# A change to a kernel

A Trainium2 kernel in Tile. Each change is traced through the code before it is run; then its result is given, and at the end why.

## The inputs

From the reference program:

~~~python
D_MODEL = 1024
BATCH = 1
SEQ = 512
DEPTH = 2
N_MIXERS = 2
N_DIFF_LAYERS = (DEPTH + 1) // 2
N_SWA_LAYERS = DEPTH // 2
DIFF_HEADS = 8
DIFF_HEAD_DIM = D_MODEL // DIFF_HEADS // 2
DIFF_Q_BLOCK = 128
SWA_Q_HEADS = 16
SWA_KV_HEADS = 4
SWA_GROUP = SWA_Q_HEADS // SWA_KV_HEADS
SWA_HEAD_DIM = D_MODEL // SWA_Q_HEADS
WINDOW = 128
SWA_BLOCK = WINDOW
ROPE_DIM = 64
ROPE_THETA = 10000.0
D_FF = 2816
CONV_WIDTH = 3
PLE_DIM = 256
EPS = 1e-6
DEPTH_2 = 1
CONV_CH = D_MODEL // 2
CONV_WIDTH_2 = 31
N_HEADS = 8
HEAD_DIM = 64
ATTN_WIDTH = N_HEADS * HEAD_DIM
D_FF_2 = ((8 * D_MODEL // 3 + 255) // 256) * 256
Q_BLOCK = 128
COL_SIZES = (2 * CONV_CH,
             ATTN_WIDTH,
             ATTN_WIDTH,
             ATTN_WIDTH,
             N_HEADS,
             D_MODEL,
             D_MODEL)
IN_COLS = sum(COL_SIZES)
COL_SPLITS = tuple(int(s) for s in np.cumsum(COL_SIZES)[:-1])
_drawn_inputs = setup_inputs
def setup_inputs(seed=0):
    out = dict(first_inputs(seed))
    for name, value in second_inputs(seed + 1).items():
        if name != "x":
            out[name + "_2"] = value
    return out
def setup_inputs(seed=0):
    import zlib
    import numpy as np
    out = dict(_drawn_inputs(seed))
    spreads = {}
    factors = {'ple_norm': 5.292,
     'swa_sinks': 8.0,
     'ffn_conv_b': 3.106,
     'g_mix_2': 5.589,
     'b_dw_2': 4.161,
     'g_conv_ln_2': 22.287,
     'b_conv_ln_2': 23.206,
     'g_q_2': 8.0,
     'g_k_2': 8.0,
     'g_ffn_2': 10.949}
    for name, (base, spread) in spreads.items():
        noise = np.random.default_rng([zlib.crc32(name.encode()), seed]).standard_normal(out[name].shape)
        drawn = base * np.exp(spread * noise) if base else spread * noise
        out[name] = __import__('jax').numpy.asarray(drawn.astype(out[name].dtype))
    for name, factor in factors.items():
        out[name] = (out[name] * factor).astype(out[name].dtype)
    return out
~~~

## The kernel

This version passes the check below. Parts that the changes do not touch are left out, as marked.

~~~python
import math
from collections import deque
from contextlib import ExitStack
from itertools import chain, cycle, islice
import numpy as np
import concourse.bass as bass
import concourse.tile as tile
from concourse import mybir
F32 = mybir.dt.float32
F32R = mybir.dt.float32r
I32 = mybir.dt.int32
AF = mybir.ActivationFunctionType
ALU = mybir.AluOpType
AX = mybir.AxisListType
PSUM = bass.MemoryType.PSUM
P = 128
D = 1024
T = 512
KD = D // P
DFF = 2816
NF = DFF // P
FCH = (11, 11)
ACC = 2
SC = 3
EPS = 1e-6
# ... lines 26 to 51 left out
def build(tc, nc, a, out, stop=99, dbg=None):
    c = Ctx()
    es = ExitStack()
    cp = es.enter_context(tc.tile_pool(name="cp", bufs=1))
    hp = es.enter_context(tc.tile_pool(name="hp", bufs=1))
    wp = es.enter_context(tc.tile_pool(name="wp", bufs=3))
    xp = es.enter_context(tc.tile_pool(name="xp", bufs=16))
    fp = es.enter_context(tc.tile_pool(name="fp", bufs=3))
    sm = es.enter_context(tc.tile_pool(name="sm", bufs=4))
    acc = es.enter_context(tc.tile_pool(name="acc", bufs=ACC, space=PSUM))
    att = es.enter_context(tc.tile_pool(name="att", bufs=2, space=PSUM))
    V, S, G, TE, Q = nc.vector, nc.scalar, nc.gpsimd, nc.tensor, nc.sync
    sp = cp.tile([P, _SPW], F32, name="sp")
    cn = cp.tile([P, 641], F32, name="cn")
    onesf = cp.tile([P, P], F32, name="onesf")
    onesr = cp.tile([P, P], F32R, name="onesr")
    epsc = cp.tile([P, 1], F32, name="epsc")
    Q.dma_start(out=sp, in_=a["sp"])
    Q.dma_start(out=cn, in_=a["cn"])
# ... lines 71 to 77 left out
    def spc(name, i=0, n=1):
        o, w = _SP[name]
        return sp[:, o + i : o + i + n]
    def rd(t):
        return t.bitcast(F32)
# ... lines 83 to 86 left out
    def act(**kw):
        name = SETS[kw["func"]]
        if aset["name"] != name:
            ld = S.preload_act_table_set(name)
            for u in aset["users"]:
                tc.add_manual_dep(ld.ins, u, nosync, reason="tables in order")
            aset.update(name=name, load=ld.ins.name, users=[])
        i = S.activation(**kw)
        tc.add_manual_dep(i.ins, aset["load"], nosync, reason="tables in order")
        aset["users"].append(i.ins.name)
    bg = deque()
    def bg_step(n=4):
        for _ in range(n):
            if bg:
                bg.popleft()()
    lo_eng = [V]
    def wunit(name, idx, n, c0=0):
        raw = wp.tile([P, n], F32, tag="wr", name="wr", bufs=2)
        Q.dma_start(out=raw, in_=a[name][idx][:, c0 : c0 + n])
        hi = wp.tile([P, n], F32R, tag="wh", name="wh")
        lo = wp.tile([P, n], F32R, tag="wl", name="wl")
        S.copy(out=hi, in_=raw)
        lo_eng[0].tensor_tensor(out=lo, in0=raw, in1=rd(hi), op=ALU.subtract)
        return hi, lo
    def split(hi, lo, src, scale=None):
        if scale is None:
            S.copy(out=hi, in_=src)
            V.tensor_tensor(out=lo, in0=src, in1=rd(hi), op=ALU.subtract)
        else:
            S.activation(out=hi, in_=src, func=AF.Copy, scale=scale)
            V.scalar_tensor_tensor(out=lo, in0=src, scalar=scale, in1=rd(hi), op0=ALU.mult, op1=ALU.subtract)
    def mm3(ps, L, R, start, stop):
        (lh, ll), (rh, rl) = L, R
        TE.matmul(ps, lh, rh, start=start, stop=False)
        TE.matmul(ps, lh, rl, start=False, stop=False)
        TE.matmul(ps, ll, rh, start=False, stop=stop)
    def rsqrt_small(v, n):
        y = sm.tile([P, n], F32, tag="rs_y", name="rs_y")
        V.tensor_scalar(out=y.bitcast(I32), in0=v.bitcast(I32), scalar1=-0.5, scalar2=1597463007.0, op0=ALU.mult, op1=ALU.add)
        for _ in range(3):
            t = sm.tile([P, n], F32, tag="rs_t", name="rs_t")
            V.tensor_tensor(out=t, in0=y, in1=y, op=ALU.mult)
            V.scalar_tensor_tensor(out=t, in0=t, scalar=-0.5, in1=v, op0=ALU.mult, op1=ALU.mult)
            y2 = sm.tile([P, n], F32, tag="rs_y", name="rs_y")
            V.scalar_tensor_tensor(out=y2, in0=t, scalar=1.5, in1=y, op0=ALU.add, op1=ALU.mult)
            y = y2
        return y
    def bcast_row(rt, dst):
        r2 = sm.tile([P, 2, 4], F32R, tag="r2", name="r2")
        V.tensor_copy(r2[:, 0], rt)
        V.tensor_tensor(out=r2[:, 1], in0=rt, in1=rd(r2[:, 0]), op=ALU.subtract)
        ps = att.tile([P, T], F32, tag="tp", name="ps_bc")
        for z in range(2):
            dg = fp.tile([P, 4, P], F32R, tag="C", name="dg")
            V.tensor_tensor(
                out=dg,
                in0=ident[:, None, :].to_broadcast([P, 4, P]),
                in1=rd(r2[:, z])[:, :, None].to_broadcast([P, 4, P]),
                op=ALU.mult,
            )
            TE.matmul(ps, onesr, dg.rearrange("p a b -> p (a b)"), start=z == 0, stop=z == 1)
        S.copy(out=dst, in_=ps)
    def token_mean(ss, dst, scale, eps=EPS):
        ps = att.tile([P, 4], F32, tag="tp", name="ps_tm")
        for t in range(4):
            TE.matmul(ps[:, t : t + 1], ss[:, t * P : (t + 1) * P], onesf[:, 0:1], start=True, stop=True)
        V.tensor_scalar(out=dst, in0=ps, scalar1=scale, scalar2=eps, op0=ALU.mult, op1=ALU.add)
# ... lines 154 to 158 left out
        Q.dma_start(out=h[k], in_=a["x"][:, k * T : (k + 1) * T])
    class Quads:
        def __init__(self):
            self.t = []
        def __getitem__(self, k):
            if k // 4 == len(self.t):
                self.t.append([xp.tile([P, 4, T], F32R, tag="X", name="xq", bufs=4) for _ in range(2)])
            return tuple(z[:, k % 4] for z in self.t[k // 4])
    def operand(kind):
        if kind == 1:
            return Quads()
        return [tuple(xp.tile([P, T], F32R, tag=t, name="x" + t, bufs=8) for t in ("O", "V")) for _ in range(KD)]
    class Norm:
# ... lines 172 to 174 left out
        def add(self, k):
# ... lines 176 to 178 left out
            sq = self.ss if k == 0 else fp.tile([P, T], F32, tag="C", name="sq")
# ... lines 180 to 185 left out
        def finish(self):
            v = sm.tile([P, 4], F32, tag="nv", name="nv")
            token_mean(self.ss, v, 1.0 / D)
            self.rt = rsqrt_small(v, 4)
            self.rb = sm.tile([P, T], F32, tag="rb", name="rb", bufs=2)
# ... lines 191 to 193 left out
    def wide(on):
        tags["next"] = cycle(("acc", "sc") if on else ("acc",))
    def bank(shape=(P, T)):
        t = next(tags["next"])
        return (acc if t == "acc" else att).tile(list(shape), F32, tag=t, name="ps_d", bufs=ACC if t == "acc" else SC)
    wide(True)
    def dense(name, idx, x, nk=KD):
        ps = bank()
        npc = -(-nk // KD)
        k0 = 0
        for pc in range(npc):
            n = (nk - k0 + npc - pc - 1) // (npc - pc)
            wh, wl = early.pop((name, idx), None) or wunit(name, idx, n * P, k0 * P)
            for j in range(n):
                k = k0 + j
                mm3(ps, (wh[:, j * P : (j + 1) * P], wl[:, j * P : (j + 1) * P]), x[k], k == 0, k == nk - 1)
            k0 += n
        bg_step()
        return ps
    def tok_major(name, idx, x):
        pss = [bank((P, 2, 256)) for _ in range(2)]
        ws = [wunit(name, idx + u, 1024) for u in range(2)]
        for t in range(4):
            for k in range(KD):
                xs = tuple(z[:, t * P : (t + 1) * P] for z in x[k])
                c0 = k % 4 * 256
                mm3(pss[t // 2][:, t % 2], xs, tuple(w[:, c0 : c0 + 256] for w in ws[k // 4]), k == 0, k == KD - 1)
        bg_step(8)
        return [pss[t // 2][:, t % 2] for t in range(4)]
    def evac_scaled(ps, rb, tag="A"):
        u = fp.tile([P, T], F32, tag=tag, name="u")
        V.tensor_tensor(out=u, in0=ps, in1=rb, op=ALU.mult)
        return u
# ... lines 227 to 234 left out
        pi = fp.tile([P, T], I32, tag="A", name="pi")
        Q.dma_start(out=pi, in_=a["positions"].partition_broadcast(P).rearrange("p a t -> p (a t)"))
        ang = fp.tile([P, T], F32, tag="A", name="ang")
        V.tensor_copy(ang, pi)
        V.tensor_scalar(out=ang, in0=ang, scalar1=invf, scalar2=None, op0=ALU.mult)
# ... lines 240 to 244 left out
            n = fp.tile([P, T], F32, tag="C", name="n")
# ... lines 246 to 248 left out
            r = fp.tile([P, T], F32, tag="B", name="r", bufs=4)
# ... lines 250 to 257 left out
        V.tensor_tensor(out=cs[0], in0=cosT, in1=rb, op=ALU.mult)
        V.tensor_tensor(out=cs[1], in0=sinT, in1=rb, op=ALU.mult)
# ... lines 260 to 262 left out
            t1 = fp.tile([P, T], F32, tag="A", name="t1")
            V.tensor_tensor(out=t1, in0=p0, in1=cs[0], op=ALU.mult)
            t2 = fp.tile([P, T], F32, tag="C", name="t2")
# ... lines 266 to 269 left out
    def rope_split(pool, psA, psB, scale=None, bufs=2):
        hl = pool.tile([P, 4, T], F32R, tag="rt", name="rt", bufs=bufs)
        for ab, t in enumerate(rope(psA, psB)):
            split(hl[:, ab], hl[:, 2 + ab], t, scale)
        return hl
    def q_stack(pool, tag, bufs, hl, j, s):
        st = pool.tile([P, T], F32R, tag=tag, name="qst", bufs=bufs)
        for b in range(2):
            Q.dma_start(out=rd(st[64 * b : 64 * b + 64]), in_=rd(hl[32 * j : 32 * j + 32, 2 * (b ^ s) : 2 * (b ^ s) + 2]))
        return st
    def k_stack(pool, tag, bufs, hl, j, s, kl):
        st = pool.tile([P, T], F32R, tag=tag, name="kst", bufs=bufs)
        for b in range(2):
            Q.dma_start(out=rd(st[64 * b : 64 * b + 64]), in_=rd(hl[32 * j : 32 * j + 32, 0:2]))
        Q.dma_start(out=rd(kl[64 * s : 64 * s + 64]), in_=rd(hl[32 * j : 32 * j + 32, 2:4]))
        return st
    def scores(ps, q, k, kl, s, qc, kc, stop=True):
# ... lines 287 to 292 stand in the diff
        ap = pes.enter_context(tc.tile_pool(name="ap0", bufs=2, reuse_waits="tile"))
        lam = sm.tile([P, 1], F32, tag="lam", name="lam", bufs=1)
        lt = sm.tile([P, 2, 64], F32, tag="lt", name="lt", bufs=1)
        lv = spc("lam", 0, 256).rearrange("p (a b d) -> p a b d", a=2, b=2)
        V.tensor_tensor(out=lt, in0=lv[:, :, 0], in1=lv[:, :, 1], op=ALU.mult)
        l2 = sm.tile([P, 2], F32, tag="l2", name="l2", bufs=1)
        V.tensor_reduce(out=l2, in_=lt, axis=AX.X, op=ALU.add)
# ... lines 300 to 306 stand in the diff
            kl = ap.tile([P, T], F32R, tag="kl", name="klo", bufs=2)
            return [k_stack(ap, "kh", 6, hl, j0 + s, s, kl) for s in range(2)], kl
        def vproj(pair):
            pss = tok_major("w_v0", pair * 2, x)
            vt = []
            for t in range(4):
                hl = xp.tile([P, 2, 256], F32R, tag="V", name="vt", bufs=8)
                split(hl[:, 0], hl[:, 1], pss[t], nm.rt[:, t : t + 1])
                vt.append(hl)
            return vt
        of = {}
        def head(hd, qs, ks, vt):
            po = att.tile([P, T], F32, tag="po", name="ps_o", bufs=1)
            at = None
            for i in range(4):
                nmx = sm.tile([P, 2], F32, tag="nmx", name="nmx")
                sums = sm.tile([P, 2], F32, tag="sums", name="sums")
                ee = []
                for s in range(2):
                    ps = att.tile([P, T], F32, tag="sc", name="ps_s", bufs=SC)
                    scores(ps, qs[s], ks[0][s], ks[1], s, slice(i * P, (i + 1) * P), slice(0, T))
                    V.tensor_reduce(out=nmx[:, s : s + 1], in_=ps, axis=AX.X, op=ALU.max, negate=True)
                    e = fp.tile([P, T], F32, tag="B", name="e", bufs=4)
# ... lines 330 to 334 left out
                S.activation(out=ee[1], in_=ee[1], func=AF.Copy, scale=rec[:, 1:2])
                V.scalar_tensor_tensor(out=ee[0], in0=ee[0], scalar=rec[:, 0:1], in1=ee[1], op0=ALU.mult, op1=ALU.subtract)
                pt = att.tile([P, 4, P], F32, tag="tp", name="ps_t")
                for kb in range(4):
                    TE.transpose(pt[:, kb], ee[0][:, kb * P : (kb + 1) * P], ident)
                if i % 2 == 0:
                    at = [ap.tile([P, 4, 256], F32R, tag="at", name="at", bufs=4) for _ in range(2)]
                qo = slice((i % 2) * P, (i % 2) * P + P)
                split(at[0][:, :, qo], at[1][:, :, qo], pt)
                if i % 2:
                    co = slice((hd % 2) * P, (hd % 2) * P + P)
                    for kb in range(4):
                        mm3(po[:, (i - 1) * P : (i + 1) * P], (vt[kb][:, 0, co], vt[kb][:, 1, co]), (at[0][:, kb], at[1][:, kb]), kb == 0, kb == 3)
                yield
            o = xp.tile([P, T], F32, tag="O", name="o", bufs=8)
            S.copy(out=o, in_=po)
# ... lines 351 to 374 stand in the diff
        def wo_part(k0, k1, m):
            ps = bank()
            wh, wl = wunit("w_o0", m, (k1 - k0) * P, k0 * P)
            for k in range(k0, k1):
                c0 = (k - k0) * P
                mm3(ps, (wh[:, c0 : c0 + P], wl[:, c0 : c0 + P]), ox[k], k == k0, k == k1 - 1)
            V.tensor_tensor(out=h[m], in0=h[m], in1=ps, op=ALU.add)
        pq, pk, vts, qs, ks = {}, {}, {}, {}, {}
        def proj(g, w):
            pa = dense("w_qk0", g * 4 + w * 2, x)
            yield
            pb = dense("w_qk0", g * 4 + w * 2 + 1, x)
            (pk if w else pq)[g] = rope_split(ap, pa, pb, None if w else 0.125)
            yield
        def stacks(g):
            for j in range(2):
# ... lines 391 to 411 left out
        fill = {hd: [] for hd in range(8)}
# ... lines 413 to 419 left out
        for hd in range(8):
            fl = chain(*fill[hd])
# ... lines 422 to 436 left out
        cs[:] = [cosT, sinT]
        for m in range(KD):
            wo_part(6, 8, m)
            nxt.add(m)
        nxt.finish()
    def swa(nm, nxt):
        x = nm.x
        pes = ExitStack()
        ap = pes.enter_context(tc.tile_pool(name="ap1", bufs=1, reuse_waits="tile"))
        hl = rope_split(ap, dense("w_qk1", 8, x), dense("w_qk1", 9, x), None, 1)
        kls = [ap.tile([P, T], F32R, tag="kl", name="klo", bufs=2) for _ in range(2)]
        ks = [k_stack(ap, "kh", 4, hl, j, j % 2, kls[j // 2]) for j in range(4)]
        ox = Quads()
        qs = {}
        def qproj(hk):
            pa = dense("w_qk1", 2 * hk, x)
# ... lines 453 to 459 stand in the diff
            vt = []
            for t in range(4):
                hl = [ap.tile([P, 256], F32R, tag="v", name="v1", bufs=8) for _ in range(2)]
                split(hl[0], hl[1], pss[t], nm.rt[:, t : t + 1])
                vt.append(hl)
            return vt
        def block(hk, n):
            lo_k, hi_k = max(n - 1, 0), min(n + 2, 4)
            w = (hi_k - lo_k) * P
            mo = (lo_k - (n - 1)) * P
            m4 = sm.tile([P, 4], F32, tag="m4", name="m4")
            s4 = sm.tile([P, 4], F32, tag="s4", name="s4")
            n4 = sm.tile([P, 4], F32, tag="n4", name="n4")
            e4 = sm.tile([P, 4], F32, tag="e4", name="e4")
            ee = []
            for g in range(4):
                ps = att.tile([P, 384], F32, tag="sc", name="ps_s", bufs=SC)
                scores(ps[:, :w], qs[hk][g], ks[hk], kls[hk // 2], hk % 2, slice(n * P, (n + 1) * P), slice(lo_k * P, hi_k * P))
                e = (ap if n % 2 else fp).tile([P, 384], F32, tag="e" if n % 2 else "B", name="e", bufs=4)
                V.tensor_tensor_reduce(
                    out=e[:, :w], in0=ps[:, :w], in1=mask[:, mo : mo + w], scale=1.0,
                    scalar=spc("sinks", 4 * hk + g), op0=ALU.add, op1=ALU.max, accum_out=m4[:, g : g + 1],
                )
                ee.append(e)
            V.tensor_scalar(out=n4, in0=m4, scalar1=-1.0, scalar2=None, op0=ALU.mult)
            V.tensor_tensor(out=e4, in0=spc("sinks", 4 * hk, 4), in1=m4, op=ALU.subtract)
            act(out=e4, in_=e4, func=AF.Exp)
            for g in range(4):
                act(out=ee[g][:, :w], in_=ee[g][:, :w], func=AF.Exp, bias=n4[:, g : g + 1], scale=1.0, accum_out=s4[:, g : g + 1])
            V.tensor_tensor(out=s4, in0=s4, in1=e4, op=ALU.add)
# ... lines 490 to 496 stand in the diff
                pt = att.tile([P, T], F32, tag="tp", name="ps_t")
                for g in range(4):
                    TE.transpose(pt[:, g * P : (g + 1) * P], ee[g][:, b * P : (b + 1) * P], ident)
                ah = tuple(ap.tile([P, T], F32R, tag="at", name="at", bufs=4) for _ in range(2))
                split(*ah, pt)
                at.append(ah)
            po = att.tile([64, T], F32, tag="po", name="ps_o", bufs=1)
            for b, ah in enumerate(at):
                vb = tuple(z[:, hk * 64 : hk * 64 + 64] for z in vt[lo_k + b])
                mm3(po, vb, ah, b == 0, b == len(at) - 1)
            par = slice((hk % 2) * 64, (hk % 2) * 64 + 64)
            ox[hk // 2 * 4]
            oh, ol = (z[par, :, n * P : (n + 1) * P] for z in ox.t[hk // 2])
            split(oh, ol, po.rearrange("p (g q) -> p g q", g=4))
            yield
        def wo_part(hf, m):
            ps = bank()
            wh, wl = wunit("w_o1", m, 4 * P, 4 * P * hf)
# ... lines 515 to 520 left out
        for _ in qproj(0):
            pass
        vt = vproj()
        wide(False)
        lo_eng[0] = G
        fill = chain(*(qproj(hk) for hk in range(1, 4)), *(wo_first(m) for m in range(KD)))
        steps = [block(hk, n) for hk in range(4) for n in range(4)]
        late = None
        for i, st in enumerate(steps):
# ... lines 530 to 532 left out
            late = st
# ... lines 534 to 536 left out
        for _ in fill:
# ... lines 538 to 545 left out
    def ffn(nm, up, down, nxt, conv=None, final=None):
        pes = ExitStack()
        gp = pes.enter_context(tc.tile_pool(name="gp", bufs=2, reuse_waits="tile"))
# ... lines 549 to 553 left out
            t = fp.tile([P, T], F32, tag="B", name="t", bufs=4)
# ... lines 555 to 559 left out
        for ch, nf in enumerate(FCH):
            gx = []
            for f in range(f0, f0 + nf):
# ... lines 563 to 566 left out
                hi = gp.tile([P, T], F32R, tag="g", name="gh", bufs=2 * max(FCH))
                lo = gp.tile([P, T], F32R, tag="g", name="gl", bufs=2 * max(FCH))
# ... lines 569 to 582 left out
    def ple(l, nm, nxt):
        pes = ExitStack()
        pp = pes.enter_context(tc.tile_pool(name="pp", bufs=1, reuse_waits="tile"))
        pr = pp.tile([P, 2, T], F32, name="pr")
        Q.dma_start(out=pr.rearrange("p a t -> p (a t)"), in_=a["p"][l])
# ... lines 588 to 591 left out
        for u in range(2):
            raw = pp.tile([P, 2, T], F32, name=f"ppw{u}")
            Q.dma_start(out=raw.rearrange("p a t -> p (a t)"), in_=a["w_pp"][2 * l + u])
            wh = pp.tile([P, 2, T], F32R, name=f"ppwh{u}")
            wl = pp.tile([P, 2, T], F32R, name=f"ppwl{u}")
            split(wh, wl, raw)
            wpr.append((wh, wl))
        for m in range(KD):
            ps = dense(f"w_pg{l}", m, nm.x)
            wh, wl = wpr[m // 4]
# ... lines 602 to 614 left out
    class MixNorm:
# ... lines 616 to 620 left out
        def add(self, k):
# ... lines 622 to 624 left out
            for ss, g in zip(self.ss, (1.0, spc("fin", k))):
                if k == 0:
                    S.activation(out=ss, in_=h[k], func=AF.Square, scale=g)
                else:
                    sq = fp.tile([P, T], F32, tag="C", name="sq")
                    S.activation(out=sq, in_=h[k], func=AF.Square, scale=g)
                    G.tensor_tensor(out=ss, in0=ss, in1=sq, op=ALU.add)
        def finish(self):
            v = sm.tile([P, 4], F32, tag="nv", name="nv")
# ... lines 634 to 637 left out
            v2 = sm.tile([P, 4], F32, tag="nv", name="nv")
            token_mean(self.ss[1], v2, 1.0 / D, 0.0)
            V.tensor_tensor(out=v2, in0=v2, in1=rf, op=ALU.mult)
            V.tensor_tensor(out=v2, in0=v2, in1=rf, op=ALU.mult)
            V.tensor_scalar(out=v2, in0=v2, scalar1=EPS, scalar2=None, op0=ALU.add)
            r2 = rsqrt_small(v2, 4)
            self.rt = sm.tile([P, 4], F32, tag="rx", name="rx", bufs=1)
            V.tensor_tensor(out=self.rt, in0=r2, in1=rf, op=ALU.mult)
            self.rb = sm.tile([P, T], F32, tag="rb", name="rb", bufs=2)
            bcast_row(self.rt, self.rb)
            rbf = sm.tile([P, T], F32, tag="rb", name="rbf", bufs=2)
            bcast_row(rf, rbf)
            for k in range(KD):
                V.scalar_tensor_tensor(out=h[k], in0=h[k], scalar=spc("fin", k), in1=rbf, op0=ALU.mult, op1=ALU.mult)
    def mix(nm, nxt):
# ... lines 653 to 670 stand in the diff
            pa = dense("w_a", 2 * m, x)
            pb = dense("w_a", 2 * m + 1, x)
            ua = evac_scaled(pa, nm.rb)
            ub = evac_scaled(pb, nm.rb)
            act(out=ub, in_=ub, func=AF.Sigmoid)
            pad = mp.tile([P, NT - 1 + T], F32, tag="cv", name="pad", bufs=8)
            G.memset(pad[:, 0 : NT - 1], 0.0)
            V.tensor_tensor(out=pad[:, NT - 1 :], in0=ua, in1=ub, op=ALU.mult)
            pads.append(pad)
        for m in range(4):
            accs.append(mp.tile([P, T], F32, tag="cv", name="cacc", bufs=8))
        def tap(m, j):
            src = pads[m][:, j : j + T]
            w = spc("dw", m * NT + j)
            if j == 0:
                V.tensor_scalar(out=accs[m], in0=src, scalar1=w, scalar2=spc("bdw", m), op0=ALU.mult, op1=ALU.add)
            elif m < 2:
                V.scalar_tensor_tensor(out=accs[m], in0=src, scalar=w, in1=accs[m], op0=ALU.mult, op1=ALU.add)
            else:
                t = fp.tile([P, T], F32, tag="C", name="tap")
                S.activation(out=t, in_=src, func=AF.Copy, scale=w)
# ... lines 692 to 773 stand in the diff
            TE.matmul(pc, sel, cl, start=False, stop=True)
            nb = fp.tile([P, T], F32, tag="A", name="nb")
            S.copy(out=nb, in_=pc)
            ee = []
# ... lines 778 to 786 stand in the diff
                e = fp.tile([P, T], F32, tag="B", name="e", bufs=4)
                V.tensor_tensor_reduce(
                    out=e[:, :wd], in0=ps[:, :wd], in1=nb[:, :wd], scale=1.0, scalar=-3.0e38,
                    op0=ALU.add, op1=ALU.max, accum_out=mx,
                )
                V.tensor_scalar(out=mx, in0=mx, scalar1=-1.0, scalar2=None, op0=ALU.mult)
                act(out=e[:, :wd], in_=e[:, :wd], func=AF.Exp, bias=mx, scale=1.0, accum_out=su)
# ... lines 794 to 882 stand in the diff
            Q.dma_start(out=out[m * P : (m + 1) * P, :], in_=h[m])
    n0 = Norm(lambda k: spc("an0", k), 1, True)
    for k in range(KD):
        load_x(k)
        if k == 3:
            early["w_qk0", 2] = wunit("w_qk0", 2, 1024)
        n0.add(k)
    rope_tables()
    n0.finish()
    rope_scaled(n0.rb)
    f0 = Norm(lambda k: spc("fn0", k), 2)
    diff_attention(n0, f0)
    if stop == 1:
        dump()
        rp_es.close()
# ... lines 898 to 946 left out
def pack(i):
# ... lines 948 to 966 left out
        for ch, nf in enumerate(FCH):
# ... lines 968 to 981 left out
    for ch, nf in enumerate(FCH):
# ... lines 983 to 985 left out
    def put(name, v):
        o, n = _SP[name]
        sp[: v.shape[0], o : o + n] = v
    for l in range(2):
        put(f"an{l}", _fm(i["attn_norm"][l]))
        put(f"fn{l}", _fm(i["ffn_norm"][l]))
        put(f"pn{l}", _fm(i["ple_norm"][l]))
        cw = i["ffn_conv_w"][l].reshape(3, 2, NF, P).transpose(3, 2, 1, 0)
        put(f"cw{l}", cw.reshape(P, -1))
        put(f"cb{l}", i["ffn_conv_b"][l].reshape(2, NF, P).transpose(2, 1, 0).reshape(P, -1))
    put("fin", _fm(i["final_norm"]))
    put("gmix", _fm(i["g_mix_2"][0]))
    put("gffn", _fm(i["g_ffn_2"][0]))
    put("lam", np.broadcast_to(i["diff_lambda"][0].reshape(1, 256), (P, 256)))
    put("subln", i["diff_subln"][0][:, None])
    put("sinks", np.broadcast_to(i["swa_sinks"][0][None], (P, 16)))
    put("dw", i["w_dw_2"][0].reshape(31, 4, P).transpose(2, 1, 0).reshape(P, -1))
    put("bdw", _fm(i["b_dw_2"][0]))
    put("lng", _fm(i["g_conv_ln_2"][0]))
# ... lines 1005 to 1011 stand in the diff
    qi, ki = np.arange(P)[:, None], np.arange(P)[None]
    cn[:, 128:256] = np.where(ki >= qi, 0.0, NEG)
    cn[:, 384:512] = np.where(ki <= qi, 0.0, NEG)
    cn[:, 512:640] = np.where(ki <= qi, 0.0, NEG)
    invf = (10000.0 ** (-np.arange(0, 64, 2, dtype=np.float64) / 64)).astype(np.float32)
    cn[:, 640] = np.tile(invf, 4)
    r["cn"] = cn
    return {k: np.ascontiguousarray(v) for k, v in r.items()}
def kernel(**inputs):
    import concourse.bacc as bacc
    from concourse.bass_utils import run_bass_kernel_spmd
    arrays = pack({k: np.asarray(v) for k, v in inputs.items()})
    nc = bacc.Bacc("TRN2", target_bir_lowering=False, num_devices=1)
    aps = {}
    for name, v in arrays.items():
# ... lines 1027 to 1032 left out
~~~

## The check

Each version is built for the chip and then run in the instruction-level simulator with its race detector on. The run must end, and the outputs must be finite and agree with the reference within bounds. A version can fail by a data race, a semaphore race, a deadlock, NaN or inf, wrong values, a read of memory that it has not written, or a refusal by the build. The simulator fills memory that was never written with NaN and refuses most reads of bytes that still belong to an earlier tile. Tile gives a tile its slot at its first write; tiles of one tag take their slots in the order in which the code first writes them, while other ready work may be reordered; a deadlock over slots is found when the kernel is built.

## Change 1, to the kernel above

~~~diff
--- before.py
+++ after.py
@@ -287,6 +287,29 @@
         hi = slice(64 * s, 64 * s + 64)
         TE.matmul(ps, q[:, qc], k[:, kc], start=True, stop=False)
         TE.matmul(ps, q[hi, qc], kl[hi, kc], start=False, stop=stop)
+    def inv_rms_factor(n):
+        return -32.0 / n
+    epsn = {}
+    for n in (64, P):
+        epsn[n] = cp.tile([P, 1], F32, name=f"eps{n}")
+        V.memset(epsn[n], n * EPS)
+    def inv_rms(u, sel, n):
+        sq = fp.tile([P, T], F32, tag="C", name="isq")
+        S.activation(out=sq, in_=u, func=AF.Square)
+        sh = fp.tile([P, T], F32R, tag="A", name="ish")
+        sl = fp.tile([P, T], F32R, tag="C", name="isl")
+        S.copy(out=sh, in_=sq)
+        G.tensor_tensor(out=sl, in0=sq, in1=rd(sh), op=ALU.subtract)
+        ps = att.tile([P, T], F32, tag="sc", name="ps_ss", bufs=SC)
+        TE.matmul(ps, sel, sh, start=True, stop=False)
+        TE.matmul(ps, sel, sl, start=False, stop=True)
+        y = fp.tile([P, T], F32, tag="C", name="iy")
+        act(out=y, in_=ps, func=AF.Ln, scale=1.0 / n, bias=epsc)
+        act(out=y, in_=y, func=AF.Exp, scale=-0.5)
+        S.activation(out=sq, in_=y, func=AF.Square, scale=0.125)
+        V.scalar_tensor_tensor(out=sq, in0=ps, scalar=epsn[n], in1=sq, op0=ALU.add, op1=ALU.mult)
+        V.scalar_tensor_tensor(out=y, in0=sq, scalar=-3.0 * n / 64, in1=y, op0=ALU.add, op1=ALU.mult)
+        return y, inv_rms_factor(n)
     def diff_attention(nm, nxt):
         x = nm.x
         pes = ExitStack()
@@ -300,7 +323,7 @@
         act(out=l2, in_=l2, func=AF.Exp)
         V.tensor_scalar(out=lam, in0=l2[:, 0:1], scalar1=l2[:, 1:2], scalar2=0.8 - 0.6 * math.exp(0.0), op0=ALU.subtract, op1=ALU.add)
         g8 = sm.tile([P, 1], F32, tag="g8", name="g8", bufs=1)
-        V.tensor_scalar(out=g8, in0=spc("subln"), scalar1=1.0 - (0.8 - 0.6 * math.exp(0.0)), scalar2=None, op0=ALU.mult)
+        V.tensor_scalar(out=g8, in0=spc("subln"), scalar1=1.0 - (0.8 - 0.6 * math.exp(0.0)), scalar2=inv_rms_factor(P), op0=ALU.mult, op1=ALU.mult)
         def q_stacks(hl, j0):
             return [q_stack(hp, "H", KD, hl, j0 + s, s) for s in range(2)]
         def k_stacks(hl, j0):
@@ -351,24 +374,8 @@
             of[hd] = o
         def head_norm(hd):
             o = of[hd]
-            sq = fp.tile([P, T], F32, tag="A", name="osq")
-            S.activation(out=sq, in_=o, func=AF.Square)
-            sh = ap.tile([P, T], F32R, tag="sqh", name="sqh", bufs=1)
-            sl_ = fp.tile([P, T], F32R, tag="C", name="sql")
-            S.copy(out=sh, in_=sq)
-            G.tensor_tensor(out=sl_, in0=sq, in1=rd(sh), op=ALU.subtract)
-            pv = att.tile([P, T], F32, tag="sc", name="ps_ss", bufs=SC)
-            TE.matmul(pv, onesr, sh, start=True, stop=False)
-            TE.matmul(pv, onesr, sl_, start=False, stop=True)
-            v = fp.tile([P, T], F32, tag="A", name="ov")
-            V.tensor_scalar(out=v, in0=pv, scalar1=1.0 / P, scalar2=EPS, op0=ALU.mult, op1=ALU.add)
-            y = fp.tile([P, T], F32, tag="C", name="oy")
-            act(out=y, in_=v, func=AF.Ln)
-            act(out=y, in_=y, func=AF.Exp, scale=-0.5)
-            S.activation(out=sq, in_=y, func=AF.Square)
-            V.scalar_tensor_tensor(out=sq, in0=sq, scalar=-0.5, in1=v, op0=ALU.mult, op1=ALU.mult)
-            V.scalar_tensor_tensor(out=y, in0=sq, scalar=1.5, in1=y, op0=ALU.add, op1=ALU.mult)
-            G.tensor_tensor(out=o, in0=o, in1=y, op=ALU.mult)
+            w, _ = inv_rms(o, onesr, P)
+            G.tensor_tensor(out=o, in0=o, in1=w, op=ALU.mult)
         ox = Quads()
         def o_split(hd):
             split(*ox[hd], of[hd], g8)
@@ -453,7 +460,7 @@
             yield
             hl = rope_split(ap, pa, dense("w_qk1", 2 * hk + 1, x), 0.125, 1)
             yield
-            qs[hk] = [q_stack(ap, "qs", 7, hl, j, hk % 2) for j in range(4)]
+            qs[hk] = [q_stack(ap, "qs", 6, hl, j, hk % 2) for j in range(4)]
             yield
         def vproj():
             pss = tok_major("w_v1", 0, x)
@@ -490,7 +497,7 @@
             r4 = sm.tile([P, 4], F32, tag="r4", name="r4")
             V.reciprocal(out=r4, in_=s4)
             for g in range(4):
-                G.tensor_scalar(out=ee[g][:, :w], in0=ee[g][:, :w], scalar1=r4[:, g : g + 1], scalar2=None, op0=ALU.mult)
+                V.tensor_scalar(out=ee[g][:, :w], in0=ee[g][:, :w], scalar1=r4[:, g : g + 1], scalar2=None, op0=ALU.mult)
             yield
             at = []
             for b in range(hi_k - lo_k):
@@ -653,18 +660,21 @@
         x = nm.x
         pes = ExitStack()
         mp = pes.enter_context(tc.tile_pool(name="mp", bufs=1, reuse_waits="tile"))
-        trir = mp.tile([P, P], F32R, name="trir")
-        idr = mp.tile([P, P], F32R, name="idr")
-        nid = mp.tile([8, 8], F32R, name="nid")
-        blkr = mp.tile([P, P], F32R, name="blkr")
+        aes = ExitStack()
+        ma = aes.enter_context(tc.tile_pool(name="ma", bufs=1, reuse_waits="tile"))
+        trir = ma.tile([P, P], F32R, name="trir")
+        idr = ma.tile([P, P], F32R, name="idr")
+        nid = ma.tile([8, 8], F32R, name="nid")
+        blkr = ma.tile([P, P], F32R, name="blkr")
         V.tensor_copy(trir, tri)
         V.tensor_copy(idr, ident)
         V.tensor_scalar(out=nid, in0=ident[0:8, 0:8], scalar1=-1.0, scalar2=None, op0=ALU.mult)
         V.memset(blkr.bitcast(I32), 0)
         V.tensor_copy(blkr[0:64, 0:64], onesf[0:64, 0:64])
         V.tensor_copy(blkr[64:128, 64:128], onesf[64:128, 64:128])
-        gq = sm.tile([P, 1], F32, tag="gq", name="gq", bufs=1)
-        V.tensor_scalar(out=gq, in0=spc("gq"), scalar1=0.125, scalar2=None, op0=ALU.mult)
+        gqk = sm.tile([P, 2], F32, tag="gqk", name="gqk", bufs=1)
+        V.tensor_scalar(out=gqk[:, 0:1], in0=spc("gq"), scalar1=0.125, scalar2=None, op0=ALU.mult)
+        V.tensor_copy(gqk[:, 1:2], spc("gk"))
         NT = 31
         pads, accs = [], []
         for m in range(4):
@@ -692,82 +702,65 @@
                 G.tensor_tensor(out=accs[m], in0=accs[m], in1=t, op=ALU.add)
         for m0 in range(2):
             for j in range(NT):
-                bg.append(lambda m=m0, j=j: tap(m, j))
-                bg.append(lambda m=m0 + 2, j=j: tap(m, j))
-        vq = Quads()
-        vt = [vq[t] for t in range(4)]
-        for hf in range(2):
-            pss = tok_major("w_v2", 2 * hf, x)
-            cols = slice(256 * hf, 256 * hf + 256)
-            for t in range(4):
-                split(vt[t][0][:, cols], vt[t][1][:, cols], pss[t], nm.rt[:, t : t + 1])
+                bg.append(lambda m=m0, j=j: (tap(m, j), tap(m + 2, j)))
         psf = bank((8, T))
         wh, wl = wunit("w_f", 0, 64)
         for k in range(KD):
             mm3(psf, (wh[:, k * 8 : k * 8 + 8], wl[:, k * 8 : k * 8 + 8]), x[k], k == 0, k == KD - 1)
         lg = fp.tile([8, T], F32, tag="A", name="lg")
         V.tensor_tensor(out=lg, in0=psf, in1=nm.rb[0:8, :], op=ALU.mult)
-        V.tensor_scalar(out=lg, in0=lg, scalar1=spc("bf")[0:8, :], scalar2=None, op0=ALU.add)
-        y = fp.tile([8, T], F32, tag="B", name="fy", bufs=4)
-        V.scalar_tensor_tensor(out=y, in0=lg, scalar=-1.0, in1=lg, op0=ALU.mult, op1=ALU.min)
+        fq, y, z, w = (sm.tile([P, 32], F32, tag="f" + n, name="f" + n, bufs=1) for n in "qyzw")
+        Q.dma_start(out=fq, in_=lg.rearrange("h (c t) -> h c t", t=32))
+        V.tensor_scalar(out=fq, in0=fq, scalar1=spc("bf"), scalar2=None, op0=ALU.add)
+        V.scalar_tensor_tensor(out=y, in0=fq, scalar=-1.0, in1=fq, op0=ALU.mult, op1=ALU.min)
         act(out=y, in_=y, func=AF.Exp)
-        z = fp.tile([8, T], F32, tag="B", name="fz", bufs=4)
         V.tensor_scalar(out=z, in0=y, scalar1=2.0, scalar2=None, op0=ALU.add)
         V.reciprocal(out=z, in_=z)
         V.tensor_tensor(out=z, in0=z, in1=y, op=ALU.mult)
-        w = fp.tile([8, T], F32, tag="B", name="fw", bufs=4)
         V.tensor_tensor(out=w, in0=z, in1=z, op=ALU.mult)
         V.tensor_scalar(out=y, in0=w, scalar1=2.0 / 17.0, scalar2=2.0 / 15.0, op0=ALU.mult, op1=ALU.add)
         for n in (13, 11, 9, 7, 5, 3, 1):
             V.tensor_tensor(out=y, in0=y, in1=w, op=ALU.mult)
             V.tensor_scalar(out=y, in0=y, scalar1=2.0 / n, scalar2=None, op0=ALU.add)
         V.tensor_tensor(out=y, in0=y, in1=z, op=ALU.mult)
-        V.scalar_tensor_tensor(out=y, in0=lg, scalar=0.0, in1=y, op0=ALU.min, op1=ALU.subtract)
+        V.scalar_tensor_tensor(out=y, in0=fq, scalar=0.0, in1=y, op0=ALU.min, op1=ALU.subtract)
+        lf = fp.tile([8, T], F32, tag="A", name="lf")
+        Q.dma_start(out=lf.rearrange("h (c t) -> h c t", t=32), in_=y)
         cc = fp.tile([8, T], F32, tag="A", name="cc")
-        V.tensor_tensor_scan(out=cc, data0=y, data1=y, initial=0.0, op0=ALU.add, op1=ALU.bypass)
-        ch = mp.tile([8, T], F32R, name="ch")
-        cl = mp.tile([8, T], F32R, name="cl")
+        V.tensor_tensor_scan(out=cc, data0=lf, data1=lf, initial=0.0, op0=ALU.add, op1=ALU.bypass)
+        ch = ma.tile([8, T], F32R, name="ch")
+        cl = ma.tile([8, T], F32R, name="cl")
         split(ch, cl, cc)
-        def unit_heads(ps, g):
+        def unit_heads(ps, g, tag, bufs):
             u = evac_scaled(ps, nm.rb)
-            sq = fp.tile([P, T], F32, tag="C", name="qsq")
-            S.activation(out=sq, in_=u, func=AF.Square)
-            qs = mp.tile([P, 2, T], F32R, tag="rt", name="qsh", bufs=2)
-            S.copy(out=qs[:, 0], in_=sq)
-            G.tensor_tensor(out=qs[:, 1], in0=sq, in1=rd(qs[:, 0]), op=ALU.subtract)
-            pv = att.tile([P, T], F32, tag="sc", name="ps_ss", bufs=SC)
-            TE.matmul(pv, blkr, qs[:, 0], start=True, stop=False)
-            TE.matmul(pv, blkr, qs[:, 1], start=False, stop=True)
-            v = fp.tile([P, T], F32, tag="A", name="qv")
-            V.tensor_scalar(out=v, in0=pv, scalar1=1.0 / 64, scalar2=EPS, op0=ALU.mult, op1=ALU.add)
-            y = fp.tile([P, T], F32, tag="C", name="qy")
-            act(out=y, in_=v, func=AF.Ln)
-            act(out=y, in_=y, func=AF.Exp, scale=-0.5)
-            S.activation(out=sq, in_=y, func=AF.Square)
-            V.scalar_tensor_tensor(out=sq, in0=sq, scalar=-0.5, in1=v, op0=ALU.mult, op1=ALU.mult)
-            V.scalar_tensor_tensor(out=y, in0=sq, scalar=1.5, in1=y, op0=ALU.add, op1=ALU.mult)
-            V.tensor_tensor(out=u, in0=u, in1=y, op=ALU.mult)
-            hl = mp.tile([P, 2, T], F32R, tag="rt", name="qhl", bufs=2)
-            split(hl[:, 0], hl[:, 1], u, g)
+            w, f = inv_rms(u, blkr, 64)
+            G.tensor_tensor(out=u, in0=u, in1=w, op=ALU.mult)
+            gs = sm.tile([P, 1], F32, tag="gs", name="gs")
+            V.tensor_scalar(out=gs, in0=g, scalar1=f, scalar2=None, op0=ALU.mult)
+            hl = ma.tile([P, 2, T], F32R, tag=tag, name="qhl", bufs=bufs)
+            split(hl[:, 0], hl[:, 1], u, gs)
             return hl
+        sts = {}
         def qk(m):
-            hq = unit_heads(dense("w_qk2", 2 * m, x), gq)
-            hk = unit_heads(dense("w_qk2", 2 * m + 1, x), spc("gk"))
-            st = []
+            pk = dense("w_qk2", 2 * m + 1, x)
+            hk = unit_heads(pk, gqk[:, 1:2], "hk", 2)
+            yield
+            pq = dense("w_qk2", 2 * m, x)
+            hq = unit_heads(pq, gqk[:, 0:1], "hq", 1)
+            yield
             for j in range(2):
                 sl = slice(64 * j, 64 * j + 64)
-                tl = [mp.tile([P, T], F32R, tag="st", name="st", bufs=10) for _ in range(3)]
+                q, k = (ma.tile([P, T], F32R, tag="st", name="st", bufs=7) for _ in range(2))
                 for b in range(2):
                     o = slice(64 * b, 64 * b + 64)
-                    Q.dma_start(out=rd(tl[0][o]), in_=rd(hq[sl, b]))
-                    Q.dma_start(out=rd(tl[1][o]), in_=rd(hk[sl, 0]))
-                    Q.dma_start(out=rd(tl[2][o]), in_=rd(hk[sl, 1]))
-                st.append(tl)
-            return st
+                    Q.dma_start(out=rd(k[o]), in_=rd(hk[sl, 0]))
+                    Q.dma_start(out=rd(q[o]), in_=rd(hq[sl, b ^ j]))
+                sts[2 * m + j] = q, k, hk[:, 1]
+            yield
         ox = Quads()
         OFF = (0, 512, 896, 1152)
-        def head(hd, st):
-            q, kh, kl = st
+        def head(hd):
+            q, kh, kl = sts[hd]
             pc = att.tile([P, T], F32, tag="tp", name="ps_c")
             sel = nid[:, hd : hd + 1].to_broadcast([8, P])
             TE.matmul(pc, sel, ch, start=True, stop=False)
@@ -778,9 +771,7 @@
             for i in range(4):
                 wd = (i + 1) * P
                 ps = att.tile([P, T], F32, tag="sc", name="ps_s", bufs=SC)
-                qi = q[:, i * P : (i + 1) * P]
-                TE.matmul(ps[:, :wd], qi, kh[:, :wd], start=True, stop=False)
-                TE.matmul(ps[:, :wd], qi, kl[:, :wd], start=False, stop=False)
+                scores(ps[:, :wd], q, kh, kl, hd % 2, slice(i * P, wd), slice(0, wd), False)
                 TE.matmul(ps[:, i * P : wd], idr, trir, start=False, stop=True)
                 mx = sm.tile([P, 1], F32, tag="mx", name="mx")
                 su = sm.tile([P, 1], F32, tag="su", name="su")
@@ -794,89 +785,121 @@
                 V.reciprocal(out=su, in_=su)
                 V.tensor_scalar(out=e[:, :wd], in0=e[:, :wd], scalar1=su, scalar2=None, op0=ALU.mult)
                 ee.append(e)
-            ah = mp.tile([P, 1280], F32R, tag="ah", name="ah", bufs=1)
-            al = mp.tile([P, 1280], F32R, tag="al", name="al", bufs=1)
+                yield
+            ah, al = (ma.tile([P, 1280], F32R, tag=n, name=n, bufs=1) for n in ("ah", "al"))
             for kb in range(4):
                 wd = T - kb * P
                 pt = att.tile([P, T], F32, tag="tp", name="ps_t")
                 for i in range(kb, 4):
                     TE.transpose(pt[:, (i - kb) * P : (i - kb + 1) * P], ee[i][:, kb * P : (kb + 1) * P], ident)
                 split(ah[:, OFF[kb] : OFF[kb] + wd], al[:, OFF[kb] : OFF[kb] + wd], pt[:, :wd])
-            po = att.tile([64, T], F32, tag="tp", name="ps_o")
+            po = att.tile([64, T], F32, tag="po", name="ps_o", bufs=1)
             for kb in range(4):
                 wd = T - kb * P
                 vb = tuple(z[:, hd * 64 : hd * 64 + 64] for z in vt[kb])
                 mm3(po[:, kb * P :], vb, (ah[:, OFF[kb] : OFF[kb] + wd], al[:, OFF[kb] : OFF[kb] + wd]), kb == 0, kb == 3)
             par = slice((hd % 2) * 64, (hd % 2) * 64 + 64)
             split(*(z[par] for z in ox[hd // 2]), po)
-        sts = [qk(0)]
-        for m in range(4):
-            if m < 3:
-                sts.append(qk(m + 1))
-            for j in range(2):
-                head(2 * m + j, sts[m][j])
-                bg_step()
-        while bg:
-            bg.popleft()()
+            yield
+        vq = Quads()
+        vt = [vq[t] for t in range(4)]
+        def vproj(hf):
+            pss = tok_major("w_v2", 2 * hf, x)
+            cols = slice(256 * hf, 256 * hf + 256)
+            for t in range(4):
+                split(vt[t][0][:, cols], vt[t][1][:, cols], pss[t], nm.rt[:, t : t + 1])
+            yield
+        for _ in chain(qk(0), vproj(0)):
+            bg_step(2)
+        wide(False)
+        fill = chain(qk(1), vproj(1), qk(2), qk(3))
+        late = None
+        for hd in range(8):
+            g = head(hd)
+            for i in range(4):
+                next(g)
+                bg_step(1)
+                if late is not None and i == 0:
+                    next(late)
+                if i < 2 or hd == 1:
+                    next(fill, None)
+            late = g
+        next(late)
+        wide(True)
+        aes.close()
+        ges = ExitStack()
+        gp = ges.enter_context(tc.tile_pool(name="mg", bufs=1, reuse_waits="tile"))
+        def gate(j, m):
+            t = evac_scaled(dense("w_g", 2 * m + j, x), nm.rb)
+            act(out=t, in_=t, func=AF.Tanh, scale=0.5)
+            return t
+        def gated(out, j, m, src):
+            t = gate(j, m)
+            wh, wl = wunit("w_ca", m, 4 * P, 4 * P * j)
+            ps = bank()
+            for k in range(4):
+                mm3(ps, (wh[:, k * P : (k + 1) * P], wl[:, k * P : (k + 1) * P]), src[k], k == 0, k == 3)
+            V.scalar_tensor_tensor(out=t if out is None else out, in0=t, scalar=1.0, in1=ps, op0=ALU.add, op1=ALU.mult)
+            return t
         def chan_sum(tiles):
             s = fp.tile([P, T], F32, tag="A", name="cs")
             G.tensor_tensor(out=s, in0=tiles[0], in1=tiles[1], op=ALU.add)
             G.tensor_tensor(out=s, in0=s, in1=tiles[2], op=ALU.add)
             G.tensor_tensor(out=s, in0=s, in1=tiles[3], op=ALU.add)
-            ps = att.tile([P, T], F32, tag="sc", name="ps_cs", bufs=SC)
-            TE.matmul(ps, onesf, s, start=True, stop=True)
-            return ps
-        ps = chan_sum(accs)
-        sqs = []
-        for m in range(4):
-            V.scalar_tensor_tensor(out=accs[m], in0=ps, scalar=-1.0 / 512, in1=accs[m], op0=ALU.mult, op1=ALU.add)
-            sq = fp.tile([P, T], F32, tag="B", name="csq", bufs=4)
-            S.activation(out=sq, in_=accs[m], func=AF.Square)
-            sqs.append(sq)
-        ps = chan_sum(sqs)
-        v = fp.tile([P, T], F32, tag="A", name="cvv")
-        V.tensor_scalar(out=v, in0=ps, scalar1=1.0 / 512, scalar2=EPS, op0=ALU.mult, op1=ALU.add)
-        y = fp.tile([P, T], F32, tag="C", name="cvy")
-        t = fp.tile([P, T], F32, tag="C", name="cvt")
-        act(out=y, in_=v, func=AF.Ln)
-        act(out=y, in_=y, func=AF.Exp, scale=-0.5)
-        V.tensor_tensor(out=t, in0=y, in1=y, op=ALU.mult)
-        V.scalar_tensor_tensor(out=t, in0=t, scalar=-0.5, in1=v, op0=ALU.mult, op1=ALU.mult)
-        V.scalar_tensor_tensor(out=y, in0=t, scalar=1.5, in1=y, op0=ALU.add, op1=ALU.mult)
-        cx = [mp.tile([P, T], F32R, tag="cv", name="cxh", bufs=8) for _ in range(4)]
-        for m in range(4):
-            V.tensor_tensor(out=accs[m], in0=accs[m], in1=y, op=ALU.mult)
-            t = fp.tile([P, T], F32, tag="B", name="csi", bufs=4)
-            act(out=t, in_=accs[m], func=AF.Silu, scale=spc("lng", m), bias=spc("lnb", m))
-            lo = mp.tile([P, T], F32R, tag="cv", name="cxl", bufs=8)
-            split(cx[m], lo, t)
-            cx[m] = (cx[m], lo)
+            return s
+        def conv_norm():
+            s = chan_sum(accs)
+            sh, sl = (fp.tile([P, T], F32R, tag="C", name="csh") for _ in range(2))
+            split(sh, sl, s)
+            ps = att.tile([P, T], F32, tag="tp", name="ps_cs")
+            TE.matmul(ps, onesr, sh, start=True, stop=False)
+            TE.matmul(ps, onesr, sl, start=False, stop=True)
+            sqs = []
+            for m in range(4):
+                V.scalar_tensor_tensor(out=accs[m], in0=ps, scalar=-1.0 / 512, in1=accs[m], op0=ALU.mult, op1=ALU.add)
+                sq = fp.tile([P, T], F32, tag="B", name="csq", bufs=4)
+                S.activation(out=sq, in_=accs[m], func=AF.Square)
+                sqs.append(sq)
+            yield
+            s = chan_sum(sqs)
+            v = sm.tile([P, 4], F32, tag="nv", name="nv")
+            token_mean(s, v, 1.0 / 512)
+            rb = fp.tile([P, T], F32, tag="B", name="crb", bufs=4)
+            bcast_row(rsqrt_small(v, 4), rb)
+            yield
+            cx = [mp.tile([P, T], F32R, tag="cv", name="cxh", bufs=8) for _ in range(4)]
+            for m in range(4):
+                G.tensor_tensor(out=accs[m], in0=accs[m], in1=rb, op=ALU.mult)
+                t = fp.tile([P, T], F32, tag="B", name="csi", bufs=4)
+                act(out=t, in_=accs[m], func=AF.Silu, scale=spc("lng", m), bias=spc("lnb", m))
+                lo = mp.tile([P, T], F32R, tag="cv", name="cxl", bufs=8)
+                split(cx[m], lo, t)
+                cx[m] = (cx[m], lo)
+            yield cx
+        cn_ = conv_norm()
+        tb, cx = [], None
+        for m in range(KD):
+            t = gp.tile([P, T], F32, tag="tb", name="tb", bufs=8)
+            gated(t, 1, m, ox)
+            tb.append(t)
+            if m < 3:
+                while bg:
+                    bg.popleft()()
+            else:
+                cx = next(cn_, None) or cx
+        mq = Quads()
         mx = []
         for m in range(KD):
-            gt = []
-            for j in range(2):
-                t = evac_scaled(dense("w_g", 2 * m + j, x), nm.rb)
-                act(out=t, in_=t, func=AF.Tanh, scale=0.5)
-                gt.append(t)
-            wh, wl = wunit("w_ca", m, 1024)
-            for j, src in enumerate((cx, ox)):
-                ps = att.tile([P, T], F32, tag="sc", name="ps_y", bufs=SC)
-                for k in range(4):
-                    w0 = (4 * j + k) * P
-                    mm3(ps, (wh[:, w0 : w0 + P], wl[:, w0 : w0 + P]), src[k], k == 0, k == 3)
-                V.scalar_tensor_tensor(out=gt[j], in0=gt[j], scalar=1.0, in1=ps, op0=ALU.add, op1=ALU.mult)
-            G.tensor_tensor(out=gt[0], in0=gt[0], in1=gt[1], op=ALU.add)
-            if m % 4 == 0:
-                mq = xp.tile([P, 4, T], F32R, tag="X", name="mh", bufs=4)
-            hi = mq[:, m % 4]
-            lo = mp.tile([P, T], F32R, tag="st", name="ml", bufs=10)
-            split(hi, lo, gt[0], 0.5)
-            mx.append((hi, lo))
+            t = gated(None, 0, m, cx)
+            G.tensor_tensor(out=t, in0=t, in1=tb[m], op=ALU.add)
+            mx.append(mq[m] if m < 4 else tuple(gp.tile([P, T], F32R, tag="mg", name="mg", bufs=8) for _ in range(2)))
+            split(*mx[m], t, 0.5)
         for m in range(KD):
             ps = dense("w_out2", m, mx)
             V.tensor_tensor(out=h[m], in0=h[m], in1=ps, op=ALU.add)
             nxt.add(m)
         nxt.finish()
+        ges.close()
         pes.close()
     def dump():
         for m in range(KD):
@@ -1005,7 +1028,7 @@
     put("lnb", _fm(i["b_conv_ln_2"][0]))
     put("gq", np.tile(i["g_q_2"][0], 2)[:, None])
     put("gk", np.tile(i["g_k_2"][0], 2)[:, None])
-    put("bf", i["b_forget_2"][0][:, None])
+    put("bf", np.repeat(i["b_forget_2"][0], 16)[:, None])
     r["sp"] = sp
     cn = np.zeros((P, _CNW), np.float32)
     cn[:, 0:128] = np.eye(P)
~~~

### Trace

1. Hunks in order.
- a. New `inv_rms`, `epsn`: fp tags "C" (`sq`, `sl`, `y`) and "A" (`sh`), PSUM "sc".
- b. `g8` takes the factor -32/128.
- c. `head_norm` calls `inv_rms`; tag "sqh" goes.
- d. swa "qs" bufs 7 to 6.
- e. swa normalisation moves from G to V.
- f. New pool `ma`; `gqk`.
- g. Taps paired in `bg`; forget gate reshaped to [128,32] by two DMAs; `unit_heads` and `qk` rewritten; tags "hk"(2), "hq"(1), "st"(7).
- h. `scores` in the mix head.
- i. `head` becomes a generator; `po` on tag "po"; new schedule; `gated`, `conv_norm`; tags "tb", "mg".
- j. `bf` repeated 16 times.

2. Maths of a, b, c. With v = ps/n + eps and y ≈ v^-0.5, `sq` = y²/64. Then (ps + n·eps)·sq = n·v·y²/64. The last line gives (n/64)(v·y² − 3)·y, and times −32/n this is y(1.5 − 0.5·v·y²), the Newton step. The factor enters once in `g8` and once in `gs`. `sq` is overwritten while `y` is live; three "C" tiles fit bufs=3. In `unit_heads`, "A" holds `u` and `sh`, two of three. Each V instruction has one PSUM input. The scalar ports check out.

3. Hunks d, e. Each `qproj` writes four "qs" tiles. With 6 slots, the third tile of group hk+1 needs a slot of group hk, last read by the `scores` of `block(hk, 3)`. The pacing loop (530 to 536) is left out, so no cycle can be shown. DMAs that wait for a slot resolve once those scores run. Hunk e is legal on V with SBUF operands.

4. Forget gate. `lg` [8, 16, 32] goes to `fq` [128, 32]: partition = h·16 + c, matching `np.repeat(b, 16)`. The rearranged side keeps the partition in dim 0 and steps later dims inside the row. The return DMA mirrors it, and the scan reads `lf` [8, T]. "A" order is `lg`, `lf`, `cc`, with no clash.

5. Score stacking. For j=0, `q` = [hi; lo] and `k` = [khi; khi]; the second matmul uses `q[0:64]` = hi against `hk[0:64, 1]`, the lo of head 0. For j=1, `q` = [lo; hi], so `q[64:128]` = hi meets `hk[64:128, 1]`. Both give hi·hi + lo·hi + hi·lo. The group stays open (`False`) and the mask matmul closes it.

6. Fill schedule. `fill` has 3+1+3+3 = 10 steps. Head 0: qk1 steps 1, 2. Head 1 (four steps): qk1 step 3, `vproj(1)`, qk2 steps 1, 2. Head 2: qk2 step 3, qk3 step 1. Head 3: qk3 steps 2, 3. So `sts[2..3]` exist before head 2, `sts[4..5]` before head 4, `sts[6..7]` before head 6. Columns 256:512 of `vt` are written in head 1 and first read by the tail of head 4. No name is missing.

7. Does "hk" with bufs=2 hold? `sts[2*m+j]` now keeps `hk[:, 1]` alive through the last `scores` of head 2m+1.
- hk0: read through head 1, i=3.
- hk1: written at head 0 i=0, read through head 3, i=3.
- hk2: written at head 1 i=2; it needs hk0's slot, freed by head 1 i=3, which comes later in program order.
- hk3: written at head 2 i=1; it needs hk1's slot, freed only at head 3 i=3.
The `split` into hk2 or hk3 can be deferred by Tile. A cycle exists only if the later head steps wait for the stalled work, for instance for a slot that it holds or behind its tiles in the code order of one tag.

8. What does stalled `unit_heads` hold? `split(hl[:, 0], hl[:, 1], u, gs)` reads `u`, so `u` keeps an "A" slot. `w` ("C") is released after the G multiply, and `pk` after `evac_scaled`. Number the "A" tiles in order of writing:
- Head 1 i=2: u(k2) is stuck until head 1 i=3 scores; sh(k2) is freed. Head 1 i=3 scores need "sc" and "B". "sc" is free. "B": ee of head 1 are four tiles, and head 0's were freed by its tail at head 1 i=0. `nb`(1) holds a second "A" slot, and sh uses the third. `bg_step` taps use "C" only. hk0 frees, and this case closes.
- Head 2 i=1: `nb`(2) is live until head 2 i=3; u(k3) is stuck; sh(k3) takes the third slot and frees it.
- Head 3 start: `nb`(3) takes a free slot; `nb`(2) is gone. Live: u(k3), `nb`(3).
- Head 3 i=0: u(q3) takes the third slot. sh(q3) needs a fourth, and frees come only from u(k3), `nb`(3) or u(q3).
u(k3) and `nb`(3) free after head 3 i=3. So sh(q3) waits for head 3 i=3.

9. Does head 3 i=3 depend on sh(q3)? In `inv_rms`, `ps = att.tile(..., tag="sc", name="ps_ss")` is first written by `TE.matmul(ps, sel, sh, ...)`, which needs sh(q3). That "sc" tile is written in program order at head 3 i=0. The `ps_s` tiles of head 3 i=1, 2, 3 carry the same tag "sc" and come later in the code. Tiles of one tag are first written in code order, so those scores cannot start before `ps_ss`(q3). The cycle reads: scores of head 3 i=1..3 wait on `ps_ss`(q3); it waits on sh(q3); sh waits on an "A" slot; u(k3) waits on hk1's release and `nb`(3) on head 3's reductions, both behind those scores; u(q3) is read by the G multiply after `w`, behind sh. No line breaks it.

10. Recheck of step 8, first case, for qk2 step 2 at head 1 i=3. It is issued after `next(g)` for i=3, so head 1's last scores precede its `ps_ss`; `nb`(1) and hk0 free independently. No cycle there. The cycle is specific to head 3, where qk3 step 2 lands at i=0. "A" uses the pool's `bufs=3` (`nb`, `u`, `ish` give no override).

11. Remaining places. "st" with 7 slots: qk3 step 3 at head 3 i=1 adds four tiles while heads 3, 4, 5 hold six; these DMAs defer until heads 3 and 4 finish. PSUM tags: acc 2, sc 3, tp 2, po 1 = 8 banks; `vproj(1)` after `wide(False)` uses both acc banks. `conv_norm` gets five `next` calls (m = 3..7), three are needed, and `cx` is kept by `or cx`. The SBUF total cannot be formed, since pool lifetimes rest on lines left out.

12. Weighing. The numerics of steps 2, 4 and 5 hold. Step 9 gives a slot cycle over tags "hk", "A" and "sc" that holds on every schedule under the stated ordering rule. A space refusal is possible but not shown. The forecast is a deadlock found at build.

Verdict before the run: it deadlocks (chance of passing: 12 in 100).

### Result

The version deadlocked.

~~~text
DeadlockException: Deadlock detected!
Tile ish_13106 (needed by I-13108, InstTensorCopy from kernel.py::301) is waiting for a slot of tag 'A' of pool 'fp' (bufs=3); all of that tag's slots are held by nb_13018, u_12968, u_13102.
Tile qhl_12988 (needed by I-12989, InstActivation from kernel.py::116) is waiting for a slot of tag 'hk' of pool 'ma' (bufs=2); all of that tag's slots are held by qhl_12302, qhl_12744.
Tile wh_13732 (needed by I-13734, InstTensorCopy from kernel.py::108) is waiting for a slot of tag 'wh' (without tag= or offset=, a tile's tag is its name) of pool 'wp' (bufs=3); all of that tag's slots are held by wh_13622, wh_13677, wh_13699.
Tile ps_d_13696 (needed by I-13703, InstMatmult from kernel.py::120) is waiting for a slot of tag 'acc' of pool 'acc' (bufs=2); all of that tag's slots are held by ps_d_13585, ps_d_13641.
Tile wr_13785 (needed by I-13786, InstDMACopy from kernel.py::105) is waiting for a slot of tag 'wr' (without tag= or offset=, a tile's tag is its name) of pool 'wp' (bufs=2); all of that tag's slots are held by wr_13730, wr_13752.
If the tiles on a line above must be live at the same time, raise bufs= for their tag or give some of them another tag.
  line 1052, in kernel: with tile.TileContext(nc) as tc:
~~~

## Trying a fix

Step 9 found this cycle: `ish_13106` waits on tag "A", held by `nb_13018`, `u_12968` and `u_13102`; `qhl_12988` waits on both "hk" slots. The repair must issue `qk(3)` only after head 3's last scores; pacing needs no extra SBUF, unlike a third "hk" slot.

~~~diff
--- before.py
+++ after.py
@@ -822,5 +822,5 @@
                 if late is not None and i == 0:
                     next(late)
-                if i < 2 or hd == 1:
+                if i < (2, 4, 1, 0, 2, 1, 0, 0)[hd]:
                     next(fill, None)
             late = g
~~~

All ten fill steps remain. `qk(3)` now runs at head 4 i=0, i=1 and head 5 i=0, after hk1's last read and before head 6. At head 4, "A" holds `nb`, `u` and `ish`, and `u` can drain. With seven "st" slots, the last stack waits only for head 4. The backlog of "wh", "acc" and "wr" should clear with the cycle. An SBUF refusal or a later fault that the deadlock hid remains the main risk. Chance of passing: 68 in 100.

The patched version passed the check.

The run confirms that moving `qk(3)` behind head 3's last scores cures the slot cycle; the patched version was not run on a chip. `qk(2)` still starts in head 1, as the change had it. The patch gives up the overlap of `qk(3)` with heads 2 and 3. The fix text's "must" is too strict: by the trace's own count, the first step of `qk(3)` could stay in head 2, as long as its second step, whose `ish` finds no "A" slot, comes after head 3's last scores; no run tested that. A third "hk" slot is another place to mend, but no run tested it or its space.

## Why change 1 failed

The deciding rule comes from the check's statement, not from the message: tiles of one tag are first written in code order. So the "sc" tile of a stalled norm stands before the score tiles that would free what it waits for. Before the change, each head's lo half was copied into an "st" tile of its own, so no head kept the tile that `unit_heads` returned alive through its scores.

On a chip. The build stops while the instructions are being ordered, so no program exists and nothing reaches a chip.

The trace in hindsight. Steps 7 to 9 decided it, by the real cause. Step 9 closed the cycle through "sc" order, a link that the message does not print.

One slip is in step 2: "Each V instruction has one PSUM input". The last `scalar_tensor_tensor` of `inv_rms` reads `sq` and `y`, so it has none.

Step 3 rested on the left-out pacing loop, and step 11 could not form the SBUF total. The patched version keeps "qs" at 6 and the same pools, so neither that tag nor space was a fault. It keeps "st" at 7 and leaves the stacks of `qk(2)` at head 2, i=0, but moves those of `qk(3)` to head 5, i=0. It therefore does not test the "st" case of step 11; the message names no wait on "st".

To carry over. When a change interleaves producer steps into a consumer loop and lengthens a tile's life, place each producer step by trip number and check that the slot it needs is freed by earlier code. If it is not, count what the stalled step holds in other tags, and check whether a same-tag tile queues the freeing work behind it.
